# A change to a kernel

A Trainium2 kernel in raw Bass. Each change is traced through the code before it is run; then its result is given, and at the end why.

## The inputs

From the reference program:

~~~python
D_MODEL = 1024
BATCH = 1
SEQ = 1024
DEPTH = 2
N_A = max(1, DEPTH // 2)
N_B = DEPTH - N_A
D_CONV = D_MODEL
CONV_K = 3
N_HEADS = 16
HEAD_DIM = D_MODEL // N_HEADS
D_ATTN = N_HEADS * HEAD_DIM
Q_BLOCK = 128
EPS = 1e-6
DEPTH_2 = 1
N_MIXERS = 2
N_MEM = 256
MIX_WIDTH = D_MODEL
MEM_HEADS = 4
MEM_WIDTH = MIX_WIDTH // 4
MEM_HEAD_DIM = MEM_WIDTH // MEM_HEADS
MAIN_WIDTH = MIX_WIDTH - MEM_WIDTH
MLA_HEADS = 12
QK_NOPE = 64
QK_ROPE = 32
V_HEAD = MAIN_WIDTH // MLA_HEADS
Q_LORA = (3 * D_MODEL) // 8
KV_LORA = D_MODEL // 4
ROPE_THETA = 10000.0
FNET_GROUPS = 4
FNET_GROUP_DIM = MAIN_WIDTH // FNET_GROUPS
MLA_IN = Q_LORA + KV_LORA + QK_ROPE + MEM_WIDTH + MIX_WIDTH
FNET_IN = MAIN_WIDTH + MEM_WIDTH + MIX_WIDTH
_drawn_inputs = setup_inputs
def setup_inputs(seed=0):
    out = dict(first_inputs(seed))
    for name, value in second_inputs(seed + 1).items():
        if name != "x":
            out[name + "_2"] = value
    return out
def setup_inputs(seed=0):
    import zlib
    import numpy as np
    out = dict(_drawn_inputs(seed))
    spreads = {}
    factors = {'a_mod_b': 3.899,
     'a_norm_g': 3.713,
     'kv_mod_b': 8.0,
     'kv_norm_g': 8.0,
     'b_mod_b': 8.0,
     'b_norm_g': 8.0,
     'final_norm_g': 2.879,
     'norm_g_l0_2': 8.0,
     'q_norm_g_l0_2': 8.0,
     'kv_norm_g_l0_2': 8.0,
     'mem_norm_g_l0_2': 8.0,
     'final_norm_g_2': 2.791}
    for name, (base, spread) in spreads.items():
        noise = np.random.default_rng([zlib.crc32(name.encode()), seed]).standard_normal(out[name].shape)
        drawn = base * np.exp(spread * noise) if base else spread * noise
        out[name] = __import__('jax').numpy.asarray(drawn.astype(out[name].dtype))
    for name, factor in factors.items():
        out[name] = (out[name] * factor).astype(out[name].dtype)
    return out
~~~

## The kernel

This version passes the check below. Parts that the changes do not touch are left out, as marked.

~~~python
import math
from contextlib import ExitStack
import numpy as np
import concourse.bass as bass
import concourse.mybir as mybir
F32 = mybir.dt.float32
F32R = mybir.dt.float32r
I32 = mybir.dt.int32
ALU = mybir.AluOpType
ACT = mybir.ActivationFunctionType
AX = mybir.AxisListType
P = 128
D = 1024
KT = D // P
TOK = 1024
HALF = 512
EPS = 1e-6
HEAD = 64
SB_HEADS = 16
MLA_HEADS = 12
ROPE = 32
RH = ROPE // 2
MEM_HEADS = 4
# ... lines 24 to 29 stand in the diff
          ("uq", 9), ("ukv", 12), ("mem", 4), ("l0_out", 8)]
FIRST = {}
_n = 0
for _name, _count in STAGES:
    FIRST[_name] = _n
    _n += _count
# ... lines 36 to 41 stand in the diff
COL = {}
_n = 0
for _name, _count in VECTORS:
    COL[_name] = _n
# ... lines 46 to 53 left out
SLOT_W = TOK + 4
LOOP = True
def repeat(eng, first, end, body):
    if LOOP and end - first > 1:
        with eng.Fori(first, end) as i:
            body(i)
    else:
        for i in range(first, end):
            body(i)
def build(nc, wall, vecs, xT, mod_a, mod_rest, pos, memT, out):
# ... lines 64 to 71 left out
    kv_d = dram("kv_d", [2 * D, TOK])
    qz_d = dram("qz_d", [2 * D, TOK])
    o_d = dram("o_d", [D, TOK])
    l0_d = dram("l0_d", [16 * P, TOK])
    q2_d = dram("q2_d", [9 * P, TOK])
    qr_d = dram("qr_d", [2, MLA_HEADS * RH, TOK])
    kr_d = dram("kr_d", [ROPE, TOK])
    kv2_d = dram("kv2_d", [MLA_HEADS * P, TOK])
    mkv_d = dram("mkv_d", [4 * P, N_MEM])
    br_d = dram("br_d", [D, TOK])
    cs_d = dram("cs_d", [2, 6 * RH, TOK])
    with ctx:
        R = sb("R", [P, KT * TOK])
        HH = sb("HH", [P, KT * TOK], F32R)
        HL = sb("HL", [P, KT * TOK], F32R)
        WST = sb("WST", [P, 2, D])
        WH = sb("WH", [P, 2, D], F32R)
        WL = sb("WL", [P, 2, D], F32R)
        ACC = sb("ACC", [P, 6, TOK])
        XS = sb("XS", [P, 3, TOK])
        SC = sb("SC", [P, 4, SLOT_W])
# ... lines 93 to 106 left out
        PS = ctx.enter_context(nc.psum_tensor("PS", [P, 8, HALF], F32))
        vec_loaded = sem("vec_loaded")
        w_hi = sem("w_hi")
        w_lo = sem("w_lo")
        chunk_done = sem("chunk_done")
        psum_freed = sem("psum_freed")
# ... lines 113 to 119 left out
        sq_done = sem("sq_done")
# ... lines 121 to 123 left out
        stat_act = sem("stat_act")
        t_ready = sem("t_ready")
        hi_ready = sem("hi_ready")
        h_ready = sem("h_ready")
# ... lines 128 to 133 left out
        rope_seq = sem("rope_seq")
        cs_loaded = sem("cs_loaded")
        mem_loaded = sem("mem_loaded")
        qk_hi = sem("qk_hi")
        qk_lo = sem("qk_lo")
        s_done = sem("s_done")
        m_done = sem("m_done")
        nb_done = sem("nb_done")
        e_done = sem("e_done")
# ... lines 143 to 153 left out
        w_loaded = [sem(f"w_loaded{i}") for i in range(2)]
        xs_loaded = [sem(f"xs_loaded{i}") for i in range(3)]
        gate_loaded = [sem(f"gate_loaded{i}") for i in range(2)]
        es_stored = [sem(f"es_stored{i}") for i in range(2)]
        rope_stored = [sem(f"rope_stored{i}") for i in range(2)]
        o_stored = [sem(f"o_stored{i}") for i in range(2)]
# ... lines 160 to 167 stand in the diff
            return PS[:, 2 * par:2 * par + 2, :] if ntok == TOK else PS[:, 2 * par, 0:ntok]
        def like(ap, ntok=TOK):
            return two(ap) if ntok == TOK else ap
        def vcol(name, k=0, n=1):
            return VEC[:, COL[name] + k:COL[name] + k + n]
        def work(s, n=TOK):
            return SC[:, s, 0:n]
        def xs(s, n=TOK, rows=P):
# ... lines 176 to 185 stand in the diff
            for n, s in enumerate(slots):
                at[s] += 16 * (dmas[n] if dmas else 1)
                XSN[stage, n] = (s, at[s])
        plan("mod_a", [n % 3 for n in range(16)])
        plan("pos", [0])
        plan("mod_rest", [(n + 1) % 3 for n in range(48)])
# ... lines 192 to 200 stand in the diff
        def xs_count(stage, n0, per, i):
            s, c = XSN[stage, n0]
            if (stage, n0 + per) not in XSN:
                return s, c
            return s, c + (XSN[stage, n0 + per][1] - c) * i
        H0, hb = {}, 0
        for name, kts in [("a_in", 8), ("a_out", 8), ("kv", 8), ("qz", 8), ("b_out", 8), ("l0", 8),
                          ("uq", 3), ("ukv", 2), ("mem", 8), ("l0_out", 8)]:
# ... lines 209 to 211 left out
        for name, kts in [("a_in", 8), ("kv", 8), ("qz", 8), ("b_out", 8), ("x3", 8), ("l0", 8),
                          ("uq", 3), ("ukv", 2), ("mem", 8), ("l0_out", 8)]:
            T0[name] = tb
            tb += kts
        SQ, STAT, sq = {}, {}, 0
        for n, (name, c) in enumerate([("a_in", 8), ("kv", 8), ("x3", 8), ("l0", 8), ("uq", 3),
                                       ("ukv", 2), ("mem", 8), ("final", 8)]):
            SQ[name], STAT[name] = (sq, c, sq + n), n
# ... lines 220 to 227 stand in the diff
        TABLE_STEPS = 18
        ROPE_STEPS = 6
        class Pass:
            def __init__(self, name, heads, rows, causal, scale, nk):
                self.name, self.heads, self.rows, self.causal = name, heads, rows, causal
# ... lines 233 to 253 left out
        def tl_count(a, h, t, half, last=False):
            n = a.tl0 + h * (a.per + a.vsteps) + a.vsteps + a.before[t] + half + 1
            return n + (a.vsteps if t == 7 and not last else 0)
        def v_count(a, h, step, first=False):
# ... lines 258 to 260 left out
        def heads_of(eng, a, body):
            body(0, 0, True, False)
            body(1, 1, False, False)
            def pair(i):
# ... lines 265 to 269 left out
        def keys_by_queries(H, a, t, half):
            lo, hi = 4 * half, min(a.nkt[t], 4 * half + 4)
            hf, q = t // 4, (t % 4) * P
            v = H[:, 4096 * hf:4096 * hf + 4096].rearrange("p (k q) -> p k q", q=HALF)
            return v[:, lo:hi, q:q + P], hi - lo
        def v_parity(a, step, j, first=False):
# ... lines 276 to 282 left out
            return (a.tl0 + odd * j + a.vsteps + a.before[t] + half + extra) % 2
        block = ctx.enter_context(nc.Block())
        @block.sync
# ... lines 286 to 301 stand in the diff
                if n >= 3:
                    sp.wait_ge(mod_acc, n - 2)
                xs_load(n % 3, xs(n % 3), mod_a[n])
# ... lines 305 to 311 stand in the diff
            sp.wait_ge(tab_seq, 1)
            def a_in(c, first):
                def mod_tile(i):
                    slot, _ = XSN["mod_rest", i]
# ... lines 316 to 333 left out
            sp.dma_start(y_d[7], work(2)).then_inc(y_stored, 16)
            sp.wait_ge(y_stored, 16 * 8)
            for k in range(8):
                if k < 3:
                    sp.wait_ge(mod_acc, 16 + 48)
                else:
                    sp.wait_ge(h_ready, H0["a_out"] + k - 2)
                xs_load(k % 3, xs(k % 3), y_d[k])
            stream(FIRST["a_out"] + 2, FIRST["b_out"] + 2)
            def rows(t, r, n):
                return t[bass.ds(r, n), :]
            def load_head(a, h):
# ... lines 346 to 352 stand in the diff
                else:
                    for s in range(2):
                        xs_load(0, XS[HEAD * s:HEAD * s + HEAD, 0, :],
                                rows(qz_d, HEAD * h, HEAD) if a is sbk else
# ... lines 357 to 366 left out
                for s in range(2):
                    src = rows(kv_d, D + HEAD * h, HEAD) if a is sbk else (
# ... lines 369 to 371 left out
            def store_out(a, h, hf, row0, dst):
                sp.wait_ge(oo_done, 2 * (a.head0 + h) + hf + 1)
                sp.dma_start(dst[bass.ds(row0 + HEAD * h, HEAD), hf * HALF:(hf + 1) * HALF],
                             ACC[0:HEAD, 2 + hf, 0:HALF]).then_inc(o_stored[hf], 16)
# ... lines 376 to 385 left out
            def load_product(stage, name, product, gate0, gate_d, stored):
                for s in range(2):
                    sp.wait_ge(o_stored[s], 16 * stored)
                for k in range(8):
                    if k >= 2:
                        sp.wait_ge(t_ready, T0[name] + k - 1)
                    sp.dma_start(work(k % 2), gate_d[gate0 + k]).then_inc(gate_loaded[k % 2], 16)
                    if k >= 3:
                        sp.wait_ge(h_ready, H0[name] + k - 2)
                    xs_load(k % 3, xs(k % 3), product[k * P:(k + 1) * P, :])
            for s in range(2):
# ... lines 397 to 432 stand in the diff
            attend(mla, br_d, 0)
            attend(mmx, br_d, MLA_HEADS * HEAD)
            load_product("lo", "l0_out", br_d, GATE0, tiles(l0_d),
                         SB_HEADS + MLA_HEADS + MEM_HEADS)
            stream(FIRST["l0_out"] + 2, CHUNKS)
            for k in range(8):
                sp.wait_ge(out_ready, k + 1)
                sp.dma_start(out[k], work(k % 4)).then_inc(out_stored[k % 4], 16)
# ... lines 441 to 443 left out
        def _(pool):
            gp = nc.gpsimd
            gp.memset(ONE[:], 1.0).then_inc(consts, 1)
            gp.memset(IDF[:], 0.0).then_inc(consts, 1)
            pool.wait_ge(consts, 2)
            gp.affine_select(out=IDF[:], in_=IDF[:], compare_op=ALU.not_equal, fill=1.0, base=0,
# ... lines 450 to 466 stand in the diff
                pool.wait_ge(qk_lo, g)
                pool.wait_ge(qk_hi, g + 1)
                if a.stacked:
# ... lines 470 to 479 left out
                gp.tensor_tensor(WL[0:r, j, 0:a.nk], XS[0:r, 1, 0:a.nk],
                                 WH[0:r, j, 0:a.nk].bitcast(F32), ALU.subtract).then_inc(qk_lo, 1)
# ... lines 482 to 487 left out
            pool.wait_ge(w_lo, FIRST["b_out"])
            def lo_heads(a):
                lo_head(a, 0, 0)
                heads_of(pool, a, lambda h, j, first, last:
# ... lines 492 to 498 stand in the diff
            pool.wait_ge(qk_lo, 3 * (SB_HEADS + MLA_HEADS + MEM_HEADS))
            lo_chunks(FIRST["l0_out"], CHUNKS)
# ... lines 501 to 517 stand in the diff
                            step(body, 2 * i + j, j, (g0 + j) // 2 + i, last and j == 1)
                    pairs = end // 2
                    tail = end == n and n % 2 == 0
                    if begin == 0:
                        pair(0)
                        begin = 1
                    repeat(act, begin, pairs - tail, pair)
                    if tail:
                        pair(pairs - 1, True)
# ... lines 527 to 532 stand in the diff
            def store_chunk(name, dst, func=ACT.Copy, ntok=TOK):
                def body(m, j, g, par):
                    act.wait_ge(chunk_done, g + 1)
                    act.wait_ge(es_stored[j], ES0[name][j] + 8 * (m - j))
                    sc.activation(like(work(j, ntok), ntok), chunk_psum(par, ntok), func)\
                        .then_inc(psum_freed, 1)
                    act.wait_ge(psum_freed, g + 1)
                    act.dma_start(dst[bass.ds(m, 1)].rearrange("a p n -> (a p) n"),
                                  work(j, ntok)).then_inc(es_stored[j], 16)
# ... lines 542 to 548 stand in the diff
            def hi_tiles(name, kts, src, shift=None, ntok=TOK, xs_stage=None, t_wait=True):
                for k in range(kts):
                    if t_wait:
                        act.wait_ge(t_ready, T0[name] + k + 1)
# ... lines 553 to 562 stand in the diff
            act.wait_ge(vec_loaded, 16)
            sc.activation(CS[:], vcol("c", 0, 8), ACT.Silu).then_inc(silu_c, 1)
            for k in range(8):
# ... lines 566 to 570 left out
            for n in range(2):
# ... lines 572 to 575 left out
                act.dma_start(cs_d[1 - n], XS[0:6 * RH, 1 + n, :]).then_inc(tab_stored, 16)
            def a_in(c):
                for i in range(4):
                    g, par = 4 * c + i, i % 2
                    act.wait_ge(w_loaded[1 - par], 16 * (2 * c + (i + 1) // 2 + 1))
                    act.wait_ge(chunk_done, g)
                    sc.activation(WH[:, 1 - par, :], WST[:, 1 - par, :], ACT.Copy).then_inc(w_hi, 1)
                    if i == 0:
                        act.wait_ge(chunk_done, g + 1)
                        sc.activation(two(work(0)), chunk_psum(par), ACT.Copy)\
                            .then_inc(psum_freed, 1)
                    if i == 3:
                        act.wait_ge(chunk_done, g + 1)
                        act.wait_ge(psum_freed, g)
                        sc.activation(two(work(3)), chunk_psum(par), ACT.Silu)\
                            .then_inc(psum_freed, 1)
            a_in(0)
            repeat(act, 1, 8, a_in)
            hi_tiles("a_out", 8, lambda k: xs(k % 3), xs_stage="y", t_wait=False)
            def out_squares(stat):
                def body(m, j, g, par):
                    act.wait_ge(psum_freed, g + 1)
# ... lines 598 to 610 stand in the diff
                act.wait_ge(xs_loaded[s], c)
                if which == 2:
                    if not (isinstance(h, int) and h == 0):
                        act.wait_ge(tr_done, v_count(a, h - 1, a.vsteps - 1,
                                                     isinstance(h, int) and h == 1))
                    sc.activation(VV[:, 0:a.nk], xs(2, a.nk), ACT.Copy).then_inc(qk_hi, 1)
# ... lines 617 to 620 left out
                if which == 0:
                    sc.activation(QH[0:r, j, :], xs(0, TOK, r), ACT.Copy).then_inc(qk_hi, 1)
                else:
                    sc.activation(WH[0:r, j, 0:a.nk], xs(1, a.nk, r), ACT.Copy).then_inc(qk_hi, 1)
# ... lines 625 to 640 left out
            def hi_tile(a, h, j, t, half, last):
                dst, n = keys_by_queries(HH, a, t, half)
                act.wait_ge(tr_done, tl_count(a, h, t, half, last))
                src = PS[:, 4 + parity(a, t, half, j, last), 0:n * P]
# ... lines 645 to 651 left out
            def attend(a):
# ... lines 653 to 672 left out
                for hf in range(2):
                    lower(a, a.heads - 1, hf)
            attend(sbk)
# ... lines 676 to 714 stand in the diff
            attend(mmx)
# ... lines 716 to 722 stand in the diff
            v = nc.vector
            def sum_clear(name):
                v.memset(work(2), 0.0).then_inc(acc_done, 1)
            def sum_add(name, m, j, ntok=TOK):
# ... lines 727 to 733 stand in the diff
                dve.wait_ge(stat_mm, 2 * s + 1)
                v.tensor_scalar(SM[:, 0, 0:n], PS[:, 4, 0:n], 1.0 / size, EPS, ALU.mult, ALU.add)\
                    .then_inc(stat_dve, 1)
                dve.wait_ge(stat_dve, 2 * s + 1)
                v.reciprocal(SM[:, 1, 0:n], SM[:, 0, 0:n]).then_inc(stat_dve, 1)
                dve.wait_ge(stat_mm, 2 * s + 2)
            def rstd_rows(ntok=TOK):
                return PS[:, 5:7, :] if ntok == TOK else PS[:, 5, 0:ntok]
            def normed(name, kts, src, tmp, gain, shift=None, ntok=TOK):
                def scaled(k):
                    if H0[name] + k >= 3:
                        dve.wait_ge(h_ready, H0[name] + max(0, k - 2))
                    v.scalar_tensor_tensor(out=like(tmp(k), ntok), in0=like(src(k), ntok),
                                           scalar=gain(k), in1=rstd_rows(ntok), op0=ALU.mult,
                                           op1=ALU.mult).then_inc(t_ready, 1)
                for k in range(min(2, kts)):
                    scaled(k)
                for k in range(kts):
                    dve.wait_ge(hi_ready, H0[name] + k + 1)
                    if shift is None:
                        v.tensor_tensor(hk(HL, k, ntok), tmp(k), hk(HH, k, ntok).bitcast(F32),
                                        ALU.subtract).then_inc(h_ready, 1)
                    else:
                        v.scalar_tensor_tensor(out=hk(HL, k), in0=tmp(k), scalar=shift(k),
                                               in1=hk(HH, k).bitcast(F32), op0=ALU.add,
                                               op1=ALU.subtract).then_inc(h_ready, 1)
                    if k + 2 < kts:
                        scaled(k + 2)
# ... lines 762 to 775 left out
            for n in range(16):
                slot, count = XSN["mod_a", n]
# ... lines 778 to 822 left out
            def a_in(c, first):
                def mods(i0):
                    for i in range(i0, i0 + 3):
                        slot, _ = XSN["mod_rest", i]
                        count = XSN["mod_rest", i][1] + 32 * c
# ... lines 828 to 863 left out
            def out_chunks(name, stat, gate):
                g0, n = FIRST[name], COUNT[name]
                def pair(i):
                    for j in range(2):
                        m, par = 2 * i + j, (g0 + j) % 2
# ... lines 869 to 874 left out
            lo_tiles("a_out", "y")
# ... lines 876 to 883 left out
            def row_max(a, h, t):
# ... lines 885 to 887 left out
                src = PS[:, 2 * (t % 2):2 * (t % 2) + 2, :] if a.nk > HALF else \
# ... lines 889 to 911 left out
            def lo_half(a, h, j, t, half, last):
                hi, n = keys_by_queries(HH, a, t, half)
                lo, _ = keys_by_queries(HL, a, t, half)
                dve.wait_ge(th_done, th_count(a, h, t, half))
                src = PS[:, 4 + parity(a, t, half, j, last), 0:n * P].rearrange("p (k q) -> p k q", q=P)
# ... lines 917 to 964 left out
            def products(name, stage):
# ... lines 966 to 972 left out
                for k in range(8):
                    if k + 1 < 8:
                        product(k + 1)
                    dve.wait_ge(hi_ready, H0[name] + k + 1)
                    v.tensor_tensor(hk(HL, k), xs(k % 3), hk(HH, k).bitcast(F32), ALU.subtract)\
                        .then_inc(h_ready, 1)
# ... lines 979 to 983 left out
            for k in range(8):
                v.scalar_tensor_tensor(out=two(rk(k)), in0=two(rk(k)), scalar=vcol("f1_g", k),
                                       in1=rstd_rows(), op0=ALU.mult, op1=ALU.mult)\
                    .then_inc(t_ready, 1)
                if k:
                    sum_add("l0", k - 1, (k - 1) % 2)
# ... lines 990 to 1005 stand in the diff
                    dve.wait_ge(xs_loaded[s_], c_)
                if b:
                    for s in range(2):
                        dve.wait_ge(rope_stored[s], 16 * b)
                v.tensor_tensor(o1, t1, cos, ALU.mult).then_inc(rope_seq, 1)
                v.tensor_tensor(m, t2, sin, ALU.mult).then_inc(rope_seq, 1)
                dve.wait_ge(rope_seq, r0 + 2)
                v.tensor_tensor(o1, o1, m, ALU.subtract).then_inc(rope_seq, 1)
                v.tensor_tensor(o2, t2, cos, ALU.mult).then_inc(rope_seq, 1)
                dve.wait_ge(rope_seq, r0 + 4)
# ... lines 1016 to 1032 stand in the diff
            sum_clear("final")
            out_chunks("l0_out", "final", lambda m: ONE[:, 0:1])
            stats("final", D)
            for k in range(8):
# ... lines 1037 to 1042 left out
        def _(pe):
            t_ = nc.tensor
            def mod_columns(groups, done):
                for grp in range(groups):
                    for f in range(8):
                        last = t_.matmul(PS[:, 7, 8 * grp + f:8 * grp + f + 1],
# ... lines 1049 to 1068 stand in the diff
                if not (isinstance(g, int) and g < 2):
                    pe.wait_ge(psum_freed, g - 1)
                for hf in range(1 if ntok < TOK else 2):
                    n = min(ntok, HALF)
                    dst = PS[:, 2 * par + hf, 0:n]
                    for k in range(kts):
# ... lines 1075 to 1093 stand in the diff
                g = a.head0 + h
                u = 8 * g + t
                if t == 0:
                    pe.wait_ge(qk_lo, 3 * g + 2)
# ... lines 1098 to 1184 left out
            project("qz")
            pe.wait_ge(consts_r, 1)
            pe.wait_ge(psum_freed, FIRST["b_out"])
            attend(sbk)
# ... lines 1189 to 1200 stand in the diff
            attend(mmx)
            project("l0_out")
            stats("final")
def kernel(**inputs):
# ... lines 1205 to 1207 left out
    def chunks(w, cols):
        kt = w.shape[0] // P
        t = np.stack([w[:, c:c + P] for c in cols]).reshape(len(cols), kt, P, P)
        t = t.transpose(0, 2, 1, 3).reshape(len(cols), P, kt * P)
        full = np.zeros((len(cols), P, D), w.dtype)
        full[:, :, :kt * P] = t
        return full
    every = lambda n: [P * i for i in range(n)]
    nope = [96 * h + i for h in range(MLA_HEADS) for i in range(HEAD)]
    rope = [96 * h + HEAD + RH * s + i for s in range(2) for h in range(MLA_HEADS) for i in range(RH)]
    a_cols = [D * part + P * c for c in range(KT) for part in (1, 2, 0, 3)]
    wall = np.concatenate([
# ... lines 1220 to 1226 stand in the diff
    freq = (1.0 / (np.float32(10000.0) ** (np.arange(0, ROPE, 2, dtype=np.float32) / np.float32(ROPE))))
    vecs = np.concatenate([
        columns(a["c"][0]), columns(a["a_mod_b"][0]), columns(a["kv_mod_b"]),
        columns(a["b_mod_b"][0]), columns(a["a_norm_g"][0]), columns(a["kv_norm_g"]),
# ... lines 1231 to 1253 left out
~~~

## The check

Each version is built for the chip and then run in the instruction-level simulator with its race detector on. The run must end, and the outputs must be finite and agree with the reference within bounds. A version can fail by a data race, a semaphore race, a deadlock, NaN or inf, wrong values, a read of memory that it has not written, or a refusal by the build. The simulator fills memory that was never written with NaN and refuses most reads of bytes that still belong to an earlier tile.

## Change 1, to the kernel above

~~~diff
--- before.py
+++ after.py
@@ -24,6 +24,7 @@
 N_MEM = 256
 Q_LORA_T = 3
 KV_LORA_T = 2
+LATENT = Q_LORA_T + KV_LORA_T
 GATE0 = 8
 L0_COLS = [0, 128, 256, 384, 512, 640, 672, 800] + [928 + P * j for j in range(8)]
 STAGES = [("a_in", 32), ("a_out", 8), ("kv", 16), ("qz", 16), ("b_out", 8), ("l0", 16),
@@ -36,6 +37,8 @@
 CHUNKS = _n
 COUNT = dict(STAGES)
 KTILES = {"uq": Q_LORA_T, "ukv": KV_LORA_T}
+LAST = {name: FIRST[name] + count - 1 for name, count in STAGES}
+INPUT_AT = {"ukv": Q_LORA_T * 1024, "mem": (Q_LORA_T + KV_LORA_T) * 1024}
 VECTORS = [("c", 8), ("a_b", 24), ("kv_b", 16), ("b_b", 24), ("a_g", 8), ("kv_g", 8), ("b_g", 8),
            ("f1_g", 8), ("l0_g", 8), ("q_g", 3), ("ckv_g", 2), ("mem_g", 8), ("f2_g", 8),
            ("conv", 24), ("freq", 1)]
@@ -160,8 +163,11 @@
         out_stored = [sem(f"out_stored{i}") for i in range(4)]
         def rk(k):
             return R[:, bass.ds(k * TOK, TOK)]
-        def hk(h, k, n=TOK):
-            return h[:, k * TOK:k * TOK + n]
+        def hk(h, k, n=TOK, name=None):
+            c = INPUT_AT.get(name, 0) + k * n
+            return h[:, c:c + n]
+        def width(name):
+            return KTILES.get(name, KT) * P
         def two(ap):
             return ap.rearrange("p (a b) -> p a b", a=2)
         def chunk_psum(par, ntok=TOK):
@@ -176,10 +182,16 @@
             return XS[0:rows, s, 0:n]
         def tiles(t):
             return t.rearrange("(m p) n -> m p n", p=P)
+        def square(name, j, ntok=TOK):
+            if name in ("uq", "ukv", "mem"):
+                return ACC[:, 2 + j, 0:ntok]
+            return work(j, ntok)
         def mem_tile(k):
             return ACC[:, 4 + k // 4, (k % 4) * N_MEM:(k % 4 + 1) * N_MEM]
-        def wall_at(g):
-            return wall[bass.ds(g, 1)].rearrange("a p n -> (a p) n")
+        def wall_at(g, w):
+            return wall[bass.ds(g, 1), :, 0:w].rearrange("a p n -> (a p) n")
+        def latent(k):
+            return xs(k) if k < Q_LORA_T else ACC[:, k - Q_LORA_T, :]
         XSN = {}
         at = [0, 0, 0]
         def plan(stage, slots, dmas=None):
@@ -192,9 +204,7 @@
         plan("y", [k % 3 for k in range(8)])
         plan("sb", [0, 1, 2] * SB_HEADS, [2, 2, 2] * SB_HEADS)
         plan("bo", [k % 3 for k in range(8)])
-        plan("uq", [0, 1, 2])
         plan("rope", [0, 1] * 3)
-        plan("ukv", [0, 1])
         plan("mla", [0, 1, 2] * MLA_HEADS, [3, 2, 2] * MLA_HEADS)
         plan("memory", [0, 1, 2] * MEM_HEADS, [2, 2, 2] * MEM_HEADS)
         plan("lo", [k % 3 for k in range(8)])
@@ -220,8 +230,9 @@
             sq += c
         ES0, es = {}, [0, 0]
         for name in ("kv", "qz", "l0", "uq", "ukv", "mem"):
-            ES0[name] = tuple(es)
-            for m in range(COUNT[name]):
+            skip = LATENT if name == "l0" else 0
+            ES0[name] = (es[0] - 16 * ((skip + 1) // 2), es[1] - 16 * (skip // 2))
+            for m in range(skip, COUNT[name]):
                 es[m % 2] += 16
         ES_END = tuple(es)
         G0 = {"b_out": 0, "l0_out": 64}
@@ -286,16 +297,16 @@
         def _(sp):
             def xs_load(slot, dst, src):
                 sp.dma_start(dst, src).then_inc(xs_loaded[slot], 16)
-            def load_chunk(g, par):
+            def load_chunk(g, par, w=D):
                 sp.wait_ge(w_lo, g - 1)
-                sp.dma_start(WST[:, par, :], wall_at(g)).then_inc(w_loaded[par], 16)
-            def stream(first, end):
+                sp.dma_start(WST[:, par, 0:w], wall_at(g, w)).then_inc(w_loaded[par], 16)
+            def stream(first, end, w=D):
                 if (end - first) % 2:
-                    load_chunk(first, first % 2)
+                    load_chunk(first, first % 2, w)
                     first += 1
                 def pair(i):
                     for j in range(2):
-                        load_chunk(first + 2 * i + j, (first + j) % 2)
+                        load_chunk(first + 2 * i + j, (first + j) % 2, w)
                 repeat(sp, 0, (end - first) // 2, pair)
             sp.dma_start(VEC[:], vecs).then_inc(vec_loaded, 16)
             for n in range(16):
@@ -305,7 +316,7 @@
                 if n % 2:
                     sp.dma_start(rk(n // 2), xT[n // 2]).then_inc(x_loaded[n // 2], 16)
             for g in range(2):
-                sp.dma_start(WST[:, g, :], wall_at(g)).then_inc(w_loaded[g], 16)
+                sp.dma_start(WST[:, g, :], wall_at(g, D)).then_inc(w_loaded[g], 16)
             sp.wait_ge(h_ready, 8)
             sp.dma_start(XS[0:6 * RH, 0, :].bitcast(I32), pos.to_broadcast([6 * RH, TOK]))\
                 .then_inc(xs_loaded[0], 16)
@@ -346,7 +357,7 @@
                 g = 3 * (a.head0 + h)
                 sp.wait_ge(qk_lo, g - 2 if not (isinstance(h, int) and h == 0) else g)
                 if a is mla:
-                    xs_load(0, XS[0:HEAD, 0, :], rows(q2_d, HEAD * h, HEAD))
+                    xs_load(0, XS[0:HEAD, 0, :], rows(q2_d, MLA_HEADS * ROPE + HEAD * h, HEAD))
                     for s in range(2):
                         xs_load(0, XS[HEAD + RH * s:HEAD + RH * s + RH, 0, :],
                                 rows(qr_d[s], RH * h, RH))
@@ -397,36 +408,43 @@
                 sp.wait_ge(es_stored[s], ES0["l0"][s])
             attend(sbk, o_d, 0)
             load_product("bo", "b_out", o_d, KT, tiles(qz_d), SB_HEADS)
-            stream(FIRST["b_out"] + 2, FIRST["uq"] + 2)
-            for s in range(2):
-                sp.wait_ge(es_stored[s], ES0["uq"][s])
-            for k in range(Q_LORA_T):
-                xs_load(k, xs(k), l0_d[k * P:(k + 1) * P, :])
             sp.dma_start(ACC[:, 4:6, :].rearrange("p a b -> p (a b)"), memT).then_inc(mem_loaded, 16)
-            stream(FIRST["uq"] + 2, FIRST["ukv"] + 2)
-            for s in range(2):
-                sp.wait_ge(es_stored[s], ES0["ukv"][s])
-                sp.dma_start(SC[0:6 * RH, s, 0:TOK], cs_d[s]).then_inc(cs_loaded, 16)
-            qrope = q2_d[MLA_HEADS * HEAD:MLA_HEADS * (HEAD + ROPE), :]
-            for b in range(3):
-                n = RH if b == 2 else 6 * RH
-                src = l0_d[5 * P:5 * P + ROPE, :] if b == 2 else None
+            stream(FIRST["b_out"] + 2, FIRST["uq"])
+            def load_rope(b):
+                n = 6 * RH if b else RH
                 if b:
                     sp.wait_ge(rope_seq, ROPE_STEPS * b)
                 for s in range(2):
-                    r0 = MLA_HEADS * RH * s + 6 * RH * b
-                    xs_load(s, XS[0:n, s, :], src[RH * s:RH * s + RH, :] if b == 2 else
-                            qrope[r0:r0 + n, :])
+                    row = MLA_HEADS * RH * s + 6 * RH * (b - 1) if b else 5 * P + RH * s
+                    xs_load(s, XS[0:n, s, :], (q2_d if b else l0_d)[row:row + n, :])
+            def store_rope(b):
+                n = 6 * RH if b else RH
                 for s in range(2):
                     sp.wait_ge(rope_seq, ROPE_STEPS * b + 3 * s + 3)
-                    dst = kr_d[RH * s:RH * s + RH, :] if b == 2 else \
-                        qr_d[s][6 * RH * b:6 * RH * b + n, :]
+                    dst = qr_d[s][n * (b - 1):n * b, :] if b else kr_d[RH * s:RH * s + RH, :]
                     sp.dma_start(dst, SC[0:n, 2 + s, 0:TOK]).then_inc(rope_stored[s], 16)
-            for k in range(KV_LORA_T):
-                if k == 0:
-                    sp.wait_ge(rope_seq, ROPE_STEPS * 3)
-                xs_load(k, xs(k), l0_d[(3 + k) * P:(4 + k) * P, :])
-            stream(FIRST["ukv"] + 2, FIRST["l0_out"] + 2)
+            def latent_stored(name, m):
+                for s in range(2):
+                    sp.wait_ge(es_stored[s], ES0[name][s] + 16 * ((m + 1 - s) // 2))
+            def first_rope():
+                sp.wait_ge(h_ready, H0["mem"] + 8)
+                for s in range(2):
+                    sp.dma_start(ACC[0:6 * RH, 4 + s, :], cs_d[s]).then_inc(cs_loaded, 16)
+                latent_stored("l0", 6)
+                load_rope(0)
+            between = {4: [first_rope],
+                       7: [lambda: store_rope(0)],
+                       8: [lambda: latent_stored("uq", Q_LORA_T), lambda: load_rope(1)],
+                       13: [lambda: store_rope(1), lambda: load_rope(2)],
+                       18: [lambda: store_rope(2)]}
+            n = 0
+            for name in ("uq", "ukv", "mem"):
+                for g in range(FIRST[name], LAST[name] + 1):
+                    load_chunk(g, g % 2, width(name))
+                    for step in between.get(n, []):
+                        step()
+                    n += 1
+            stream(FIRST["l0_out"], FIRST["l0_out"] + 2)
             for s in range(2):
                 sp.wait_ge(es_stored[s], ES_END[s])
                 sp.wait_ge(rope_stored[s], 48)
@@ -450,17 +468,17 @@
                              pattern=[[-1, P]], channel_multiplier=1).then_inc(consts, 1)
             gp.affine_select(out=LATER[:], in_=ONE[:], compare_op=ALU.is_ge, fill=0.0, base=0,
                              pattern=[[1, P]], channel_multiplier=-1).then_inc(consts, 1)
-            def lo_chunk(g, par):
+            def lo_chunk(g, par, w):
                 pool.wait_ge(w_hi, g + 1)
-                gp.tensor_tensor(WL[:, par, :], WST[:, par, :], WH[:, par, :].bitcast(F32),
+                gp.tensor_tensor(WL[:, par, 0:w], WST[:, par, 0:w], WH[:, par, 0:w].bitcast(F32),
                                  ALU.subtract).then_inc(w_lo, 1)
-            def lo_chunks(first, end):
+            def lo_chunks(first, end, w=D):
                 if (end - first) % 2:
-                    lo_chunk(first, first % 2)
+                    lo_chunk(first, first % 2, w)
                     first += 1
                 def pair(i):
                     for j in range(2):
-                        lo_chunk(first + 2 * i + j, (first + j) % 2)
+                        lo_chunk(first + 2 * i + j, (first + j) % 2, w)
                 repeat(pool, 0, (end - first) // 2, pair)
             def lo_head(a, h, j):
                 g = 3 * (a.head0 + h)
@@ -492,7 +510,9 @@
                          None if last else lo_head(a, h + 1, 1 - j))
             lo_heads(sbk)
             pool.wait_ge(qk_lo, 3 * SB_HEADS)
-            lo_chunks(FIRST["b_out"], FIRST["l0_out"])
+            lo_chunks(FIRST["b_out"], FIRST["uq"])
+            for name in ("uq", "ukv", "mem"):
+                lo_chunks(FIRST[name], LAST[name] + 1, width(name))
             pool.wait_ge(w_lo, FIRST["l0_out"])
             lo_heads(mla)
             lo_heads(mmx)
@@ -501,17 +521,18 @@
         @block.scalar
         def _(act):
             sc = nc.scalar
-            def stage(name, bodies, round_next=True):
+            def stage(name, bodies, following=None, begin=0):
                 g0, n = FIRST[name], COUNT[name]
                 def step(body, m, j, half, last):
                     g, par = g0 + m, (g0 + j) % 2
-                    if round_next or not last:
+                    if following or not last:
+                        w = width(following if last else name)
                         act.wait_ge(w_loaded[1 - par], 16 * (half + par + 1))
                         act.wait_ge(chunk_done, g)
-                        sc.activation(WH[:, 1 - par, :], WST[:, 1 - par, :], ACT.Copy)\
+                        sc.activation(WH[:, 1 - par, 0:w], WST[:, 1 - par, 0:w], ACT.Copy)\
                             .then_inc(w_hi, 1)
                     body(m, j, g, par)
-                begin = 0
+                begin //= 2
                 for end, body in bodies:
                     def pair(i, last=False):
                         for j in range(2):
@@ -527,6 +548,15 @@
                     begin = pairs
                 if n % 2:
                     step(body, n - 1, 0, (g0 + n - 1) // 2, True)
+            def head_chunks(name, end, body):
+                for m in range(end):
+                    g = FIRST[name] + m
+                    par = g % 2
+                    act.wait_ge(w_loaded[1 - par], 16 * (g // 2 + par + 1))
+                    act.wait_ge(chunk_done, g)
+                    sc.activation(WH[:, 1 - par, :], WST[:, 1 - par, :], ACT.Copy)\
+                        .then_inc(w_hi, 1)
+                    body(m, m % 2, g, par)
             def first_chunk(g):
                 act.wait_ge(w_loaded[g % 2], 16 * (g // 2 + 1))
                 sc.activation(WH[:, g % 2, :], WST[:, g % 2, :], ACT.Copy).then_inc(w_hi, 1)
@@ -542,7 +572,7 @@
                 return body
             def squares(name, k, src, ntok=TOK):
                 act.wait_ge(acc_done, SQ[name][2] + k)
-                sc.activation(work(k % 2, ntok), src, ACT.Square).then_inc(sq_done, 1)
+                sc.activation(square(name, k % 2, ntok), src, ACT.Square).then_inc(sq_done, 1)
             def rstd(name):
                 act.wait_ge(stat_dve, 2 * STAT[name] + 2)
                 sc.activation(SM[:, 2, :], SM[:, 1, :], ACT.Sqrt).then_inc(stat_act, 1)
@@ -553,10 +583,11 @@
                     else:
                         s, c = XSN[xs_stage, k]
                         act.wait_ge(xs_loaded[s], c)
-                    if k == 0:
+                    if k == 0 and name not in INPUT_AT:
                         act.wait_ge(chunk_done, FIRST[name])
                     if shift is None:
-                        sc.activation(hk(HH, k, ntok), src(k), ACT.Copy).then_inc(hi_ready, 1)
+                        sc.activation(hk(HH, k, ntok, name), src(k), ACT.Copy)\
+                            .then_inc(hi_ready, 1)
                     else:
                         sc.activation(hk(HH, k, ntok), src(k), ACT.Identity, bias=shift(k))\
                             .then_inc(hi_ready, 1)
@@ -598,13 +629,13 @@
                     act.wait_ge(acc_done, SQ[stat][2] + m)
                     sc.activation(work(j), rk(m), ACT.Square).then_inc(sq_done, 1)
                 return body
-            stage("a_out", [(8, out_squares("kv"))])
+            stage("a_out", [(8, out_squares("kv"))], "kv")
             rstd("kv")
             hi_tiles("kv", 8, lambda k: xs(k % 3), lambda k: MOD[:, 24 + k:25 + k])
-            stage("kv", [(16, store_chunk("kv", tiles(kv_d)))])
+            stage("kv", [(16, store_chunk("kv", tiles(kv_d)))], "qz")
             hi_tiles("qz", 8, lambda k: xs(k % 3), lambda k: MOD[:, 40 + k:41 + k])
             stage("qz", [(8, store_chunk("qz", tiles(qz_d))),
-                         (16, store_chunk("qz", tiles(qz_d), ACT.Silu))], round_next=False)
+                         (16, store_chunk("qz", tiles(qz_d), ACT.Silu))])
             def hi_head(a, h, j, which):
                 n = 3 * h + which
                 s, c = xs_count(a.name, which, 3, h)
@@ -676,39 +707,42 @@
             act.wait_ge(chunk_done, FIRST["b_out"])
             first_chunk(FIRST["b_out"])
             hi_tiles("b_out", 8, lambda k: xs(k % 3))
-            stage("b_out", [(8, out_squares("x3"))])
+            stage("b_out", [(8, out_squares("x3"))], "l0")
             rstd("x3")
             for k in range(8):
                 act.wait_ge(t_ready, T0["x3"] + k + 1)
                 squares("l0", k, rk(k))
             rstd("l0")
             hi_tiles("l0", 8, lambda k: xs(k % 3))
-            stage("l0", [(8, store_chunk("l0", tiles(l0_d))),
-                         (16, store_chunk("l0", tiles(l0_d), ACT.Silu))])
-            for k in range(Q_LORA_T):
-                s, c = XSN["uq", k]
-                act.wait_ge(xs_loaded[s], c)
-                squares("uq", k, xs(k))
-            rstd("uq")
-            hi_tiles("uq", Q_LORA_T, lambda k: xs(k))
-            stage("uq", [(9, store_chunk("uq", tiles(q2_d)))])
-            for k in range(KV_LORA_T):
-                s, c = XSN["ukv", k]
-                act.wait_ge(xs_loaded[s], c)
-                if k == 0:
-                    act.wait_ge(rope_seq, 3 * ROPE_STEPS)
-                squares("ukv", k, xs(k))
-            rstd("ukv")
-            hi_tiles("ukv", KV_LORA_T, lambda k: xs(k))
-            stage("ukv", [(12, store_chunk("ukv", tiles(kv2_d)))])
-            act.wait_ge(mem_loaded, 16)
-            for s in range(2):
-                act.wait_ge(es_stored[s], ES0["mem"][s])
-            for k in range(8):
-                squares("mem", k, mem_tile(k), N_MEM)
-            rstd("mem")
+            store_l0 = store_chunk("l0", tiles(l0_d))
+            def latent_chunk(m, j, g, par):
+                if m == 4:
+                    rstd("uq")
+                if m == 6:
+                    rstd("ukv")
+                if m >= LATENT:
+                    store_l0(m, j, g, par)
+                else:
+                    act.wait_ge(chunk_done, g + 1)
+                    sc.activation(two(latent(m)), chunk_psum(par), ACT.Copy)\
+                        .then_inc(psum_freed, 1)
+                    act.wait_ge(psum_freed, g + 1)
+                    name, k = ("uq", m) if m < Q_LORA_T else ("ukv", m - Q_LORA_T)
+                    squares(name, k, latent(m))
+                if m == 6:
+                    act.wait_ge(mem_loaded, 16)
+                    for k in range(8):
+                        squares("mem", k, mem_tile(k), N_MEM)
+                if m == 7:
+                    rstd("mem")
+            head_chunks("l0", 8, latent_chunk)
+            stage("l0", [(16, store_chunk("l0", tiles(l0_d), ACT.Silu))], "uq", begin=8)
+            hi_tiles("uq", Q_LORA_T, latent)
+            hi_tiles("ukv", KV_LORA_T, lambda k: latent(Q_LORA_T + k))
             hi_tiles("mem", 8, mem_tile, ntok=N_MEM)
-            stage("mem", [(4, store_chunk("mem", tiles(mkv_d), ntok=N_MEM))], round_next=False)
+            stage("uq", [(9, store_chunk("uq", tiles(q2_d)))], "ukv")
+            stage("ukv", [(12, store_chunk("ukv", tiles(kv2_d)))], "mem")
+            stage("mem", [(4, store_chunk("mem", tiles(mkv_d), ntok=N_MEM))])
             for s in range(2):
                 act.wait_ge(es_stored[s], ES_END[s])
             attend(mla)
@@ -716,7 +750,7 @@
             act.wait_ge(chunk_done, FIRST["l0_out"])
             first_chunk(FIRST["l0_out"])
             hi_tiles("l0_out", 8, lambda k: xs(k % 3))
-            stage("l0_out", [(8, out_squares("final"))], round_next=False)
+            stage("l0_out", [(8, out_squares("final"))])
             rstd("final")
         @block.vector
         def _(dve):
@@ -727,7 +761,7 @@
                 q0, _, a0 = SQ[name]
                 dve.wait_ge(sq_done, q0 + m + 1)
                 dve.wait_ge(acc_done, a0 + m + 1)
-                v.tensor_tensor(work(2, ntok), work(2, ntok), work(j, ntok), ALU.add)\
+                v.tensor_tensor(work(2, ntok), work(2, ntok), square(name, j, ntok), ALU.add)\
                     .then_inc(acc_done, 1)
             def stats(name, size, ntok=TOK):
                 n, s = ntok // P, STAT[name]
@@ -990,16 +1024,30 @@
             sum_add("l0", 7, 1)
             stats("l0", D)
             normed("l0", 8, rk, lambda k: xs(k % 3), lambda k: vcol("l0_g", k))
-            sum_clear("uq")
-            for k in range(Q_LORA_T):
-                sum_add("uq", k, k % 2)
-            stats("uq", Q_LORA_T * P)
-            normed("uq", Q_LORA_T, lambda k: xs(k), lambda k: xs(k), lambda k: vcol("q_g", k))
+            parts = (("uq", Q_LORA_T, TOK, latent, "q_g"),
+                     ("ukv", KV_LORA_T, TOK, lambda k: latent(Q_LORA_T + k), "ckv_g"),
+                     ("mem", 8, N_MEM, mem_tile, "mem_g"))
+            for name, kts, ntok, src, gain in parts:
+                sum_clear(name)
+                for k in range(kts):
+                    sum_add(name, k, k % 2, ntok)
+                stats(name, kts * P, ntok)
+                for k in range(kts):
+                    v.scalar_tensor_tensor(out=like(src(k), ntok), in0=like(src(k), ntok),
+                                           scalar=vcol(gain, k), in1=rstd_rows(ntok),
+                                           op0=ALU.mult, op1=ALU.mult).then_inc(t_ready, 1)
+            for name, kts, ntok, src, _ in parts:
+                for k in range(kts):
+                    dve.wait_ge(hi_ready, H0[name] + k + 1)
+                    v.tensor_tensor(hk(HL, k, ntok, name), src(k),
+                                    hk(HH, k, ntok, name).bitcast(F32), ALU.subtract)\
+                        .then_inc(h_ready, 1)
             dve.wait_ge(cs_loaded, 32)
             for b in range(3):
-                n = RH if b == 2 else 6 * RH
+                n = 6 * RH if b else RH
                 t1, t2, m = (XS[0:n, i, :] for i in range(3))
-                cos, sin, o1, o2 = (SC[0:n, i, 0:TOK] for i in range(4))
+                cos, sin = (ACC[0:n, 4 + i, :] for i in range(2))
+                o1, o2 = (SC[0:n, 2 + i, 0:TOK] for i in range(2))
                 r0 = ROPE_STEPS * b
                 for s in range(2):
                     s_, c_ = XSN["rope", 2 * b + s]
@@ -1016,17 +1064,6 @@
                 v.tensor_tensor(m, t1, sin, ALU.mult).then_inc(rope_seq, 1)
                 dve.wait_ge(rope_seq, r0 + 5)
                 v.tensor_tensor(o2, o2, m, ALU.add).then_inc(rope_seq, 1)
-            dve.wait_ge(rope_stored[0], 48)
-            sum_clear("ukv")
-            for k in range(KV_LORA_T):
-                sum_add("ukv", k, k % 2)
-            stats("ukv", KV_LORA_T * P)
-            normed("ukv", KV_LORA_T, lambda k: xs(k), lambda k: xs(k), lambda k: vcol("ckv_g", k))
-            sum_clear("mem")
-            for k in range(8):
-                sum_add("mem", k, k % 2, N_MEM)
-            stats("mem", D, N_MEM)
-            normed("mem", 8, mem_tile, mem_tile, lambda k: vcol("mem_g", k), ntok=N_MEM)
             attend(mla)
             attend(mmx)
             products("l0_out", "lo")
@@ -1049,20 +1086,25 @@
                                          ACC[:, grp, f * P:(f + 1) * P], ONE[:, 0:1],
                                          start=True, stop=True)
                 last.then_inc(mod_mm, 1)
-            def stats(name, ntok=TOK):
+            def column_sums(name, ntok=TOK):
                 _, c, a0 = SQ[name]
-                s, n = STAT[name], ntok // P
+                n = ntok // P
                 pe.wait_ge(acc_done, a0 + 1 + c)
                 for t in range(n):
                     last = t_.matmul(PS[:, 4, t:t + 1], SC[:, 2, t * P:(t + 1) * P], ONE[:, 0:1],
                                      start=True, stop=True)
                 last.then_inc(stat_mm, 1)
-                pe.wait_ge(stat_act, s + 1)
+            def spread_rstd(name, ntok=TOK):
+                n = ntok // P
+                pe.wait_ge(stat_act, STAT[name] + 1)
                 for t in range(n):
                     last = t_.matmul(PS[:, 5 + t // 4, (t % 4) * P:(t % 4 + 1) * P],
                                      SM[:, 2, t:t + 1].to_broadcast([P, P]), IDF[:],
                                      start=True, stop=True)
                 last.then_inc(stat_mm, 1)
+            def stats(name, ntok=TOK):
+                column_sums(name, ntok)
+                spread_rstd(name, ntok)
             def chunk(name, g, par, first, ntok=TOK):
                 kts = KTILES.get(name, KT)
                 pe.wait_ge(w_lo, g + 1)
@@ -1075,19 +1117,23 @@
                         if first and hf == 0:
                             pe.wait_ge(h_ready, H0[name] + k + 1)
                         w = slice(k * P, (k + 1) * P)
-                        h = slice(k * TOK + hf * HALF, k * TOK + hf * HALF + n)
+                        c = INPUT_AT.get(name, 0) + k * ntok + hf * HALF
+                        h = slice(c, c + n)
                         for i, (a, b) in enumerate(((WH, HH), (WL, HH), (WH, HL))):
                             last = t_.matmul(dst, a[:, par, w], b[:, h], start=(k == 0 and i == 0),
                                              stop=(k == kts - 1 and i == 2))
                 last.then_inc(chunk_done, 1)
-            def project(name, ntok=TOK):
+            def project(name, ntok=TOK, between={}):
                 g0, n = FIRST[name], COUNT[name]
-                for m in range(2):
+                begin = max(between, default=1) // 2 + 1
+                for m in range(2 * begin):
                     chunk(name, g0 + m, (g0 + m) % 2, m == 0, ntok)
+                    if m in between:
+                        between[m]()
                 def pair(i):
                     for j in range(2):
                         chunk(name, g0 + 2 * i + j, (g0 + j) % 2, False, ntok)
-                repeat(pe, 1, n // 2, pair)
+                repeat(pe, begin, n // 2, pair)
                 if n % 2:
                     chunk(name, g0 + n - 1, (g0 + n - 1) % 2, False, ntok)
             def scores(a, h, j, t, start=False):
@@ -1189,12 +1235,12 @@
             project("b_out")
             stats("x3")
             stats("l0")
-            project("l0")
-            stats("uq")
+            project("l0", between={3: lambda: column_sums("uq"), 4: lambda: spread_rstd("uq"),
+                                   5: lambda: column_sums("ukv"), 6: lambda: spread_rstd("ukv"),
+                                   7: lambda: column_sums("mem", N_MEM),
+                                   8: lambda: spread_rstd("mem", N_MEM)})
             project("uq")
-            stats("ukv")
             project("ukv")
-            stats("mem", N_MEM)
             project("mem", N_MEM)
             pe.wait_ge(psum_freed, FIRST["l0_out"])
             attend(mla)
@@ -1220,7 +1266,7 @@
         chunks(a["a_w_in"][0], a_cols), chunks(a["a_w_out"][0], every(8)),
         chunks(a["w_kv"], every(16)), chunks(a["b_w_qz"][0], every(16)),
         chunks(a["b_w_out"][0], every(8)), chunks(a["w_in_l0_2"], L0_COLS),
-        chunks(a["w_uq_l0_2"][:, nope + rope], every(9)), chunks(a["w_ukv_l0_2"], every(12)),
+        chunks(a["w_uq_l0_2"][:, rope + nope], every(9)), chunks(a["w_ukv_l0_2"], every(12)),
         chunks(a["w_mem_kv_l0_2"], every(4)), chunks(a["w_out_l0_2"], every(8))])
     def columns(vec):
         return vec.reshape(-1, P).T
~~~

### Trace

1. The diff, in order.
 - Constants: `LATENT` = 5, `LAST`, `INPUT_AT`.
 - `hk`, `width`, `square`, `wall_at`, `latent`: columns of HH/HL, partial WST widths, squares in ACC 2 and 3, latents in XS 0-2 and ACC 0-1.
 - Plans "uq" and "ukv" are removed; `ES0` gets a `skip` for "l0".
 - sync: widths, mla rows of `q2_d`, `memT` loaded earlier, rope steps placed between chunk loads.
 - gpsimd: widths.
 - scalar: `stage` with `following` and `begin`, `head_chunks`, `latent_chunk`.
 - vector: three statistics in a row, rope tables in ACC 4-5.
 - tensor: `column_sums`, `spread_rstd`, `project(..., between)`.
 - Host: rope columns of w_uq come first.

2. Chunk numbers: a_in 0, a_out 32, kv 40, qz 56, b_out 72, l0 80, uq 96, ukv 105, mem 117, l0_out 121, end 129. SP streams 74-95, then 96-120 one by one, then 121 and 122. None is missed or doubled. Widths are 384, 256 and 1024. `stage("l0", ..., "uq", begin=8)` rounds chunk 96 with width 384, the last step of uq rounds 105 with 256, and the last step of ukv rounds 117 with 1024. Pool subtracts the same widths and PE reads `kts * P` columns. No unwritten weight is read.

3. Does interleaving statistics on PE lock up? At m=3 ACT rounds 84, copies chunk 83 into ACC 0 and squares it, waiting only for uq's adds. PE runs chunk 83, then `column_sums("uq")`, needing squares of chunks 80-82. At m=4 ACT rounds 85, then `rstd("uq")` waits for DVE, which waits for those column sums. PE's chunk 84 needs `w_lo` 85, whose rounding ACT did at m=3; then `spread_rstd` gets `stat_act`. At m=6 chunk 86 was rounded at m=5, and `rstd("ukv")` needs only column sums after chunk 85. The eight memory squares wait for DVE's ukv work, whose spread follows chunk 86. At m=7 `rstd("mem")` follows column sums after chunk 87. PE's chunk 88 was rounded earlier in that step. `project` runs ten chunks directly, since 8 // 2 + 1 = 5, and pairs 5-7 after. The cycle does not close.

4. Are the latents overwritten while in use? XS 0-2 were l0's temporaries; ACT writes after `chunk_done` 81, and PE's first chunk waited for every l0 `h_ready`. DVE scales a latent after its `sq_done`. PS banks 5-6 are rewritten only after `stat_act`, which follows DVE's preceding reads. HH ranges are 0-3071, 3072-5119 and 5120-7167, disjoint and within 8192. HL is written after `hi_ready`, and ACT's first copy waits for `chunk_done` 96.

5. Rope: tables go into ACC 4-5 after `h_ready` reaches `H0["mem"] + 8`, so the memory tiles are consumed. `latent_stored("uq", 3)` covers chunks 0-2, exactly 384 rope rows. `store_rope(b)` is issued before the DVE trip that waits for it. The mla row offset 12 * 32 = 384 matches `rope + nope`. Nothing is left open here.

6. Now `ES0`. kv and qz each put eight stores on each parity, so both semaphores end qz at 16 * 16 = 256. Formerly `ES0["l0"]` = (256, 256). Now `skip` = 5 gives (256 - 48, 256 - 32) = (208, 224). For `store_chunk` this is right: m=5, j=1 waits 224 + 8 * 4 = 256; m=6, j=0 waits 208 + 48 = 256; m=7 waits 272. `latent_stored("l0", 6)` waits 256 and 272, which includes the kr chunk m=5.

7. Who else reads `ES0["l0"]`? The unchanged lines before `attend(sbk, o_d, 0)` on SP:
 `sp.wait_ge(es_stored[s], ES0["l0"][s])`.
 That wait used to mean that every kv and qz store had landed. It now passes with three even and two odd qz stores outstanding.

8. Does another wait close it? In `store_chunk`, ACT's m=14 waits `es_stored[0]` for 128 + 8 * 14 = 240 and m=15 waits `es_stored[1]` for 240, so stores through m=13 are ordered through ACT before m=14 and 15. Stores 14 and 15 themselves, from `work(0)` and `work(1)` to `qz_d` tiles 14 and 15, are issued after those waits. ACT's printed code then goes to `attend(sbk)` without an `es_stored` wait; only `attend(mla)` has one. The next printed waits that reach 256 are in `store_l0`, m=5 and m=6, well after b_out.

9. Which accesses meet those stores? The attention loads read `kv_d` and q rows 0-1023 of `qz_d`, which are m=0-7, already stored. But `load_product("bo", "b_out", o_d, KT, tiles(qz_d), SB_HEADS)` issues `sp.dma_start(work(k % 2), gate_d[gate0 + k])`: k=6 reads tile 14 and k=7 reads tile 15. The same function writes `work(0)` and `work(1)` from k=0 and k=1 on, the very sources of the unfinished stores. Its printed waits are `o_stored`, `t_ready` and `h_ready`; none counts the ACT store's completion.

10. Could the queues order it? The Trainium skill, under DMA bandwidth and descriptors, says two DMAs are not ordered by sharing an engine or queue, and that a reader must wait on the full completion semaphore. The stores are on ACT's queue and the loads on SP's. The long attention between them makes wrong bytes unlikely, but it is elapsed time, not an order. Part of the attention code is left out; no printed line supplies the lost wait.

11. Earlier `memT`: the load follows `load_product`, which waited for all sixteen output stores on each `o_stored` semaphore, so attention's ACC results are out. Some ACC users are left out and cannot be checked; nothing printed contradicts the move.

12. Weighing: the chunk, statistics and rope rearrangement traces cleanly, with finite values expected. What remains is the shared constant: lowered for l0's new store numbering, it weakens the wait that ordered the last two qz stores before reuse of SC slots 0 and 1 and before the gate reads. The missing order exists on every schedule, so the forecast is a reported data race between store and gate load (or an earlier user of those slots), with some room for an unseen wait.

Verdict before the run: it fails with a data race (chance of passing: 17 in 100).

### Result

The version failed with a data race.

~~~text
RaceCondition: Single-core race (core 0)
WRITE(SC) without proper synchronization with prior op READ(SC) that updates es_stored0 to 256, but this WRITE only waited on es_stored0 >= 240. The prior op is SDMA packets on HWDGE queue of Activation (qActDynamicHW) engines 0,1,2,3,4,5,6,7,8,9,10,11,12,13,14,15 (#32 on engine 0).
Prior Instruction I-1703 : ACT DMACopy wait:S[psum_freed]>=71 out=[dt.float32@qz_d_set+1835008:[[1024, 128], [1, 1024]]] in=[dt.float32@SC_set:[[4112, 128], [1, 1024]]] queue=qActDynamicHW mode=Copy oob_is_err=True cce_op=AluOpType.bypass single_packet=False ant_dge_precooked=True  update:S[es_stored0]+=16
Current Instruction I-1716 : ACT Activation wait:S[s_done]>=1 out=[dt.float32@SC_set:[[4112, 128], [1, 128]]] in=[dt.float32@PS_set:[[4096, 128], [1, 128]], 0, -0.125, 0] func=ActivationFunctionType.Sigmoid  update:S[e_done]++1
~~~

## Trying a fix

Step 7 found it, with step 8: I-1703, the m=14 qz store, raises es_stored0 to 256. SP's wait before `attend(sbk, o_d, 0)` now gives 208, so I-1716 inherits only ACT's 240. That wait must name the end of qz, 256 on both parities; `ES0["l0"]` stays right for `store_chunk`.

~~~diff
--- before.py
+++ after.py
@@ -406,5 +406,5 @@
                     xs_load(k % 3, xs(k % 3), product[k * P:(k + 1) * P, :])
             for s in range(2):
-                sp.wait_ge(es_stored[s], ES0["l0"][s])
+                sp.wait_ge(es_stored[s], ES0["qz"][s] + 8 * COUNT["qz"])
             attend(sbk, o_d, 0)
             load_product("bo", "b_out", o_d, KT, tiles(qz_d), SB_HEADS)
~~~

`ES0["qz"]` is 128 on each parity and 8 * 16 adds 128, so SP waits for 256 before the first attention loads, as before the change. ACT's writes and the gate loads follow those loads. All 256 are already issued by ACT, so no deadlock arises. The remaining risk is a second fault in the moved latents, memory tiles or rope steps, whose older users in ACC are partly left out. Chance of passing: 77 in 100.

The patched version passed the check.

The run confirms that the restored count of 256 on both parities orders attention's writes behind the qz stores; it was not run on a chip. The patch cures the fault and gives up only the overlap of the last qz stores with attention's first loads. "All 256 are already issued by ACT" is not assured: SP may arrive first, but ACT issues those stores without needing this wait. The gate loads are covered too.

## Why change 1 failed

The rule is from the Trainium skill's DMA page: only the full completion increment shows that a DMA is finished; issuing it first on ACT's queue does not. In the passing kernel SP's wait held back the head loads, and `xs_loaded` then held back ACT and, likely through left-out lines, `s_done`.

The result on a chip could be wrong, since the store may send Sigmoid results to `qz_d`; no run on a chip is shown.

The trace in hindsight. The forecast of a data race was right. Steps 6 and 7 decided it, and step 8 found the exact count that the message prints. Step 7 counts one even store too many: before that wait SP's load of chunk 73 had waited for `w_lo` 72, which follows ACT's waits for 224 on each parity, so two stores of each parity can be outstanding there, not three even ones. The pair in step 9, the gate loads, had no printed wait for the last two stores either, but the checker met attention's write to SC slot 0 first; step 12 allowed for "an earlier user of those slots". Steps 8 and 10 rested partly on left-out attention lines, and the result settles that no unseen wait ordered that write behind store 14. The pass of the patched version also settles, for the simulator, the doubts of step 11 and of the try's forecast about ACC, and bears out steps 3 to 5.

To carry over. When a change shifts a semaphore base to suit a new store numbering, check each other wait that used the old base as the end of the stage before, and recount which DMAs it now leaves in flight, both for slots that they still read and for data that they still write.
